# A change to a kernel

A Trainium2 kernel in raw Bass. Each change is traced through the code before it is run; then its result is given, and at the end why.

## The inputs

From the reference program:

~~~python
D_MODEL = 1024
BATCH = 1
SEQ = 512
DEPTH = 1
GRID_W = 64
N_MEM = 256
HEAD_DIM = 64
MIX_WIDTH = D_MODEL
POOL_WIDTH = MIX_WIDTH // 4
POOL_WINDOWS = (2, 4, 8, 16)
POOL_GROUP = POOL_WIDTH // len(POOL_WINDOWS)
MLSTM_WIDTH = MIX_WIDTH // 4
MLSTM_HEADS = MLSTM_WIDTH // HEAD_DIM
MLSTM_CHUNK = 128
MLSTM_CONV = 5
ATTN_Q_WIDTH = MIX_WIDTH // 2
ATTN_Q_HEADS = ATTN_Q_WIDTH // HEAD_DIM
ATTN_KV_HEADS = ATTN_Q_HEADS // 4
ATTN_KV_WIDTH = ATTN_KV_HEADS * HEAD_DIM
Q_BLOCK = 128
ROPE_THETA = 10000.0
IN_SPLITS = (POOL_WIDTH, MLSTM_WIDTH, MLSTM_WIDTH, MLSTM_WIDTH, MLSTM_WIDTH,
             2 * MLSTM_HEADS, 2 * MLSTM_HEADS, ATTN_Q_WIDTH, ATTN_KV_WIDTH, ATTN_KV_WIDTH)
IN_COLS = sum(IN_SPLITS)
CA_HEADS = 4
CA_WIDTH = D_MODEL // 2
CA_HEAD_DIM = CA_WIDTH // CA_HEADS
N_EXPERTS = 16
EC_CAPACITY_FACTOR = 2
D_FF_EXPERT = 2 * D_MODEL
EPS = 1e-6
F32 = jnp.float32
CTX_LEN = 256
MLA_HEADS = 8
MLA_NOPE = 64
MLA_ROPE = 32
MLA_V = 64
Q_LORA = 256
KV_LORA = 128
def setup_inputs(seed=0):
    out = dict(first_inputs(seed))
    for name, value in second_inputs(seed + 1).items():
        if name != "x":
            out[name + "_2"] = value
    return out
def setup_inputs(seed=0):
    import zlib
    import numpy as np
    out = dict(_drawn_inputs(seed))
    spreads = {}
    factors = {'mlstm_norm_g': 3.433,
     'q_norm_g': 8.0,
     'k_norm_g': 8.0,
     'norm_mem_g': 5.406,
     'ctx_2': 5.752,
     'b_mod_2': 8.0,
     'norm_g_2': 8.0,
     'g_cq_2': 8.0,
     'w_uq_2': 5.453,
     'g_ckv_2': 8.0,
     'rpb_2': 55.545}
    for name, (base, spread) in spreads.items():
        noise = np.random.default_rng([zlib.crc32(name.encode()), seed]).standard_normal(out[name].shape)
        drawn = base * np.exp(spread * noise) if base else spread * noise
        out[name] = jnp.asarray(drawn.astype(out[name].dtype))
    for name, factor in factors.items():
        out[name] = (out[name] * factor).astype(out[name].dtype)
    return out
~~~

## The kernel

This version passes the check below. Parts that the changes do not touch are left out, as marked.

~~~python
import math
from contextlib import ExitStack
import numpy as np
import concourse.bass as bass
from concourse import mybir
F32 = mybir.dt.float32
F32R = mybir.dt.float32r
ACT = mybir.ActivationFunctionType
ALU = mybir.AluOpType
AX = mybir.AxisListType.X
P = 128
D = 1024
KD = D // P
S = 512
T = S // P
# ... lines 16 to 21 left out
PADL = 8
# ... lines 23 to 37 left out
QK_MLA = NOPE + ROPE
Q_LORA, KV_LORA = 256, 128
NA_H, NA_KR, NA_KC = 8, 8, 16
ROPE_THETA = 10000.0
BANK = 512
NBANK = 8
# ... lines 44 to 50 stand in the diff
IN_COLS = 2064
MAIN = IN_COLS - 16
C2 = {"ckv": 0, "kb": 160, "vb": 672, "cq": 1184, "za": 1440, "qb": 1952, "zb": 2464, "ga": 2976, "gb": 4000}
C_ID, C_ONE, C_COS, C_SIN, C_IOTA, C_COS2, C_SIN2, C_END = np.cumsum([0, 128, 128, 128, 128, 64, 64, 64]).tolist()
def shape_constants():
    c = np.zeros((P, C_END), np.float32)
# ... lines 57 to 75 left out
class Banks:
# ... lines 77 to 84 left out
    def take_at(self, bank):
        if bank is None:
# ... lines 87 to 93 left out
    def at(self, g):
        return self.psum[:, g % NBANK, :]
    def acquire(self, pe, g):
        if g >= NBANK:
            pe.wait_ge(self.free_sem[g % NBANK], g // NBANK)
    def filled(self, ins, g):
        ins.then_inc(self.full_sem[g % NBANK], 1)
    def full(self, eng, g):
        eng.wait_ge(self.full_sem[g % NBANK], g // NBANK + 1)
    def release(self, ins, g):
        ins.then_inc(self.free_sem[g % NBANK], 1)
    def drained(self, eng, g):
        eng.wait_ge(self.free_sem[g % NBANK], g // NBANK + 1)
def build(nc, a, out):
    ctx = ExitStack()
    pe, act, dve, pool, sp = nc.tensor, nc.scalar, nc.vector, nc.gpsimd, nc.sync
    with ctx:
        sems = {}
        def sem(name):
            if name not in sems:
                sems[name] = ctx.enter_context(nc.semaphore(name))
            return sems[name]
        def sb(name, cols, parts=P):
            return ctx.enter_context(nc.sbuf_tensor(name, [parts, cols], F32))
        psum = ctx.enter_context(nc.psum_tensor("psum", [P, NBANK, BANK], F32))
        B = Banks(nc, ctx, psum)
# ... lines 120 to 133 left out
        taken = [0]
        def sm(n, parts=P):
            o = taken[0]
            taken[0] += n
            assert taken[0] <= SMALL
            return small[0:parts, o:o + n]
# ... lines 140 to 149 left out
        ident = const[:, C_ID:C_ID + P]
# ... lines 151 to 164 left out
        stat = sm(64)
# ... lines 166 to 177 left out
        def link(ins):
            n_dve[0] += 1
            ins.then_inc(dve_step, 1)
            dve.wait_ge(dve_step, n_dve[0])
# ... lines 182 to 223 left out
        ymixT = cut(hn_flat, 0, KD, S)
# ... lines 225 to 273 left out
        oaT = cut(slot(6), 0, 4, S)
# ... lines 275 to 288 left out
        obT = cut(hn_flat, 2048, 4, S)
# ... lines 290 to 308 left out
        def copy(eng, o, i, scale=None, bias=None):
            if eng is act:
                kw = {}
                if scale is not None:
                    kw["scale"] = scale
                if bias is not None:
                    kw["bias"] = bias
                return act.activation(o, i, ACT.Identity, **kw)
            if scale is None and bias is None:
                return dve.tensor_copy(o, i)
            if scale is None:
                return dve.tensor_scalar(o, i, bias, None, ALU.add)
            if bias is None:
                return dve.tensor_scalar(o, i, scale, None, ALU.mult)
            return dve.tensor_scalar(o, i, scale, bias, ALU.mult, ALU.add)
# ... lines 324 to 327 left out
        def rms_rows(src, dst, tiles, width, mark):
# ... lines 329 to 333 left out
            def on_act(junk=None):
                for t in range(tiles):
                    act.activation((junk or dst)[:, t, :], src[:, t, :], ACT.Square,
                                   accum_out=ss[:, t:t + 1]).then_inc(squared, 1)
                act.wait_ge(mean_ready, turn)
                act.activation(rt, ms, ACT.Sqrt).then_inc(root_ready, 1)
            def on_dve():
                dve.wait_ge(squared, rows)
                dve.tensor_scalar(ms, ss, 1.0 / width, EPS, ALU.mult, ALU.add).then_inc(mean_ready, 1)
                dve.wait_ge(root_ready, turn)
                link(dve.reciprocal(rs, rt))
                for t in range(tiles):
                    dve.tensor_scalar(dst[:, t, :], src[:, t, :], rs[:, t:t + 1], None, ALU.mult).then_inc(mark, 1)
            return on_act, on_dve
        def add_norm(groups, src, dst, mark, arrived=None):
# ... lines 349 to 353 left out
            def on_act():
                for t in range(T):
# ... lines 356 to 359 left out
                    act.activation(dst[:, t, :], src[:, t, :], ACT.Square, accum_out=ss[:, t:t + 1]).then_inc(squared, 1)
                    act.wait_ge(mean_ready, turn[0] + t + 1)
                    act.activation(rt[:, t:t + 1], ms[:, t:t + 1], ACT.Sqrt).then_inc(root_ready, 1)
            def on_dve():
                for t in range(T):
                    for n, g in enumerate(groups[2 * t:2 * t + 2]):
                        o = x_sb[:, t, n * BANK:(n + 1) * BANK]
                        B.full(dve, g)
                        B.release(dve.tensor_tensor(o, B.at(g), o, ALU.add), g)
                    dve.wait_ge(squared, turn[1] + t + 1)
                    dve.tensor_scalar(ms[:, t:t + 1], ss[:, t:t + 1], 1.0 / D, EPS, ALU.mult, ALU.add).then_inc(mean_ready, 1)
                    dve.wait_ge(root_ready, turn[0] + t + 1)
                    link(dve.reciprocal(rs[:, t:t + 1], rt[:, t:t + 1]))
                    dve.tensor_scalar(dst[:, t, :], src[:, t, :], rs[:, t:t + 1], None, ALU.mult).then_inc(mark, 1)
# ... lines 374 to 381 left out
        def turn_tiles(groups, src, mark, tiles=range(T)):
            for t, half in ((t, half) for t in tiles for half in range(2)):
                g = groups[2 * t + half]
                pe.wait_ge(mark, t + 1)
                B.acquire(pe, g)
                for k in range(4):
                    ins = pe.transpose(B.at(g)[:, k * P:(k + 1) * P], src[:, t, (4 * half + k) * P:(4 * half + k + 1) * P], ident)
                B.filled(ins, g)
        def drain_tiles(eng, groups, dst, scale, bias=None):
            for i, g in enumerate(groups):
                t, half = i // 2, i % 2
                if (half == 0) == (eng is act):
                    B.full(eng, g)
                    for k in range(4 * half, 4 * half + 4):
                        ins = copy(eng, dst[:, k, t * P:(t + 1) * P], B.at(g)[:, (k % 4) * P:(k % 4 + 1) * P],
                                   scale[:, k:k + 1], None if bias is None else bias[:, k:k + 1])
# ... lines 398 to 402 left out
        def transpose_rows(groups, src, tiles):
            per = BANK // (tiles * P)
            for i, g in enumerate(groups):
                B.acquire(pe, g)
                for k in range(i * per, (i + 1) * per):
                    for t in range(tiles):
                        o = ((k - i * per) * tiles + t) * P
                        ins = pe.transpose(B.at(g)[:, o:o + P], src[:, t, k * P:(k + 1) * P], ident)
                B.filled(ins, g)
        def drain_rows(eng, groups, tiles, dst, scale=None, bias=None):
            per = BANK // (tiles * P)
            for i, g in enumerate(groups):
                if (g % 2 == 0) == (eng is act):
                    B.full(eng, g)
                    for k in range(i * per, (i + 1) * per):
                        o = (k - i * per) * tiles * P
                        ins = copy(eng, dst[:, k, :], B.at(g)[:, o:o + tiles * P],
                                   None if scale is None else scale[:, k:k + 1],
                                   None if bias is None else bias[:, k:k + 1])
                    B.release(ins, g)
        def drain(eng, g, o, i, scale=None, bias=None):
# ... lines 424 to 449 stand in the diff
            n_scores, per_turn = SCORE_BANKS // banks_each, nkt // banks_each
            starts = [sum(segs[:i]) for i in range(nseg)]
            def score_at(u):
                o = (u % n_scores) * banks_each * BANK
                return flat[:, o:o + width]
# ... lines 455 to 477 stand in the diff
                        ins = pe.matmul(score_at(u)[:, starts[s]:starts[s] + segs[s]], q_at(heads[c][j], qt), k_at(heads[c][j], s),
                                        start=True, stop=True)
# ... lines 480 to 500 stand in the diff
            def on_pe():
                for g in entry:
# ... lines 503 to 515 stand in the diff
                        act.wait_ge(maxed, before + i + 1)
# ... lines 517 to 551 stand in the diff
                        dve.wait_ge(scored, before + i + 1)
                        if bias is None:
# ... lines 554 to 578 stand in the diff
        norm1_act, norm1_dve = add_norm([], x_sb, hn, hn_mix, arrived=[sem("x_in0"), sem("x_in1")])
        g_h1 = B.take(2 * T)
        g_gate = B.take(1)
        g_kca = B.take(2)
        g_vca = B.take(2)
        def first_turns_pe():
# ... lines 585 to 589 left out
            B.acquire(pe, g)
            pe.transpose(B.at(g)[:, 0:n_rows], rows, ident[0:n_rows, 0:n_rows])
            B.filled(pe.transpose(B.at(g)[0:2 * ML_H, P:P + 2], gate_b_rows, ident[0:2, 0:2]), g)
            turn_tiles(g_h1, hn, hn_mix)
        def columns_act():
            g = g_columns[0]
            B.full(act, g)
            act.activation(columns, B.at(g)[:, 0:n_rows], ACT.Identity)
            B.release(act.activation(gate_bias, B.at(g)[0:2 * ML_H, P:P + 2], ACT.Identity), g)
        def memory_pe():
# ... lines 600 to 602 left out
            for i, g in enumerate(g_kca):
                B.acquire(pe, g)
# ... lines 605 to 608 left out
            for m, g in enumerate(g_vca):
                B.acquire(pe, g)
# ... lines 611 to 629 left out
        def round_in_part(i):
            b, c, n, o, used = in_parts[i]
            act.wait_ge(w_in_loaded[b], 16 * len(W_IN_COLS[b]))
            if used is not None:
                B.full(act, used)
            act.activation(w_hi[:, :, o:o + n], w_in[b][:, :, c:c + n], ACT.Identity).then_inc(in_rounded, 1)
# ... lines 636 to 656 left out
        def hT_split_act():
            for g in g_h1:
                B.drained(act, g)
            act.activation(hT_hi[:], hT, ACT.Identity).then_inc(sem("hT_rounded"), 1)
# ... lines 661 to 684 left out
        def project_act():
            then = {0: (4,), 1: (5,), 3: (6,), 5: (7,)}
            for c, g in enumerate(g_chan):
# ... lines 688 to 690 left out
                dst = upad[:, c, PADL:PADL + S] if c < 2 else qkpad[:, c - 2, 2:2 + S]
# ... lines 692 to 694 left out
            for t, g in enumerate(g_akv):
                B.full(act, g)
                act.activation(ak[:, t], B.at(g)[:, 0:128].rearrange("p (h d) -> p h d", h=2),
                               ACT.Identity).then_inc(sem("ak"), 1)
# ... lines 699 to 779 left out
        def gates_act():
            act.wait_ge(sem("neg_abs_f"), 1)
            act.activation(e_f, e_f, ACT.Exp).then_inc(sem("exp_f"), 1)
            act.wait_ge(sem("exp_f"), 1)
            act.activation(l_f, e_f, ACT.Ln, bias=1.0).then_inc(sem("log_f"), 1)
        def gate_columns_act():
# ... lines 786 to 788 left out
            act.activation(gcols[:, 0:2], v[:, 0:2], ACT.Identity).then_inc(sem("gate_columns"), 1)
# ... lines 790 to 812 left out
        def mod_pool(lo, hi):
            for k in range(lo, hi):
# ... lines 815 to 826 left out
                pool.tensor_tensor(total, total, w, ALU.add).then_inc(mod_added, 1)
# ... lines 828 to 938 left out
        def mlstm_values_act(h):
            for d, g in enumerate(g_mo[h]):
                B.full(act, g)
                v = B.at(g)[:, 0:T * V_MOVE].rearrange("p (t e) -> p t e", t=T)
                act.activation((hsum, htmp)[d][:, :, h, :], v[:, :, 0:HD], ACT.Identity).then_inc(sem("ml_values"), 1)
# ... lines 944 to 947 left out
        def mlstm_pool():
            for h in range(ML_H):
                for d in range(2):
# ... lines 951 to 953 left out
                    pool.affine_select(out=v, in_=v, pattern=[[0, T], [sign, P]], compare_op=ALU.is_ge, fill=0.0,
                                       base=0, channel_multiplier=-sign).then_inc(sem(f"ml_masked{d}"), 1)
# ... lines 956 to 973 left out
        def mlstm_size_dve():
# ... lines 975 to 983 left out
            dve.reciprocal(den, size).then_inc(sem("ml_size"), 1)
# ... lines 985 to 999 left out
        def mlstm_mean_dve():
            dve.wait_ge(sem("ml_squares"), 1)
            link(dve.tensor_reduce(stat[:, 0:16].rearrange("p (t h) -> p t h", t=T), htmp, AX, ALU.add))
            dve.tensor_scalar(stat[:, 16:32], stat[:, 0:16], 1.0 / HD, EPS, ALU.mult, ALU.add).then_inc(sem("head_means"), 1)
        def mlstm_root_act():
            act.wait_ge(sem("head_means"), 2)
            act.activation(stat[:, 0:16], stat[:, 16:32], ACT.Sqrt).then_inc(sem("head_roots"), 1)
        def mlstm_recip_dve():
            dve.wait_ge(sem("head_roots"), 2)
            dve.reciprocal(stat[:, 16:32], stat[:, 0:16]).then_inc(sem("ml_recip"), 1)
# ... lines 1010 to 1012 left out
        def mlstm_out_drain(eng):
            drain_rows(eng, g_mlT, T, ymixT[:, 2:4, :])
        def rope_pairs(v, heads):
            even, odd = v[:, :, :, 0::2], v[:, :, :, 1::2]
            cos, sin = (const[:, c:c + 128].rearrange("p (t f) -> p t f", t=T).unsqueeze(2).to_broadcast([P, T, heads, 32])
                        for c in (C_COS, C_SIN))
            t0, t1 = (r[:, 0:heads, :] for r in rope_t)
            for t in range(T):
# ... lines 1021 to 1025 left out
                ins = dve.tensor_tensor(odd[:, t], odd[:, t], t0, ALU.add)
# ... lines 1027 to 1031 left out
        def heads_dve():
# ... lines 1033 to 1035 left out
            for v, heads, gn, o, name in head_groups:
                sq = sq_q[:, :, 0:heads, :]
                link(dve.tensor_tensor(sq, v, v, ALU.mult))
                link(dve.tensor_reduce(stat[:, o:o + T * heads].rearrange("p (t h) -> p t h", t=T), sq, AX, ALU.add))
            means = stat[:, 0:N_HEAD_ROWS]
            dve.tensor_scalar(means, means, 1.0 / HD, EPS, ALU.mult, ALU.add).then_inc(sem("head_means"), 1)
            dve.wait_ge(sem("head_roots"), 1)
            link(dve.reciprocal(means, means))
            dve.wait_ge(sem("head_rows_in"), 16 * 3)
            for v, heads, gn, o, name in head_groups:
                rs = stat[:, o:o + T * heads].rearrange("p (t h) -> p t h", t=T).unsqueeze(3).to_broadcast([P, T, heads, HD])
                link(dve.tensor_tensor(v, v, rs, ALU.mult))
                flat = v.rearrange("p t h d -> p (t h) d")
                link(dve.tensor_tensor(flat, flat, gn.unsqueeze(1).to_broadcast([P, T * heads, HD]), ALU.mult))
                rope_pairs(v, heads).then_inc(sem("roped"), 1)
                if name == "q":
                    dve.wait_ge(sem("roped"), 1)
        def heads_act():
            act.wait_ge(sem("head_means"), 1)
            means = stat[:, 0:N_HEAD_ROWS]
            act.activation(means, means, ACT.Sqrt).then_inc(sem("head_roots"), 1)
        def heads_pe():
            pe.wait_ge(sem("roped"), 1)
            for i, g in enumerate(g_qT):
                B.acquire(pe, g)
                for t in range(T):
                    ins = pe.transpose(B.at(g)[:, t * P:(t + 1) * P], aq[:, t, 2 * i:2 * i + 2, :].rearrange("p g d -> p (g d)"), ident)
# ... lines 1063 to 1065 left out
            B.acquire(pe, g)
            for t in range(T):
                ins = pe.transpose(B.at(g)[:, t * P:(t + 1) * P], ak[:, t].rearrange("p h d -> p (h d)"), ident)
# ... lines 1069 to 1072 left out
            drain(eng, g_kT[0], kT_at, B.at(g_kT[0]))
        def heads_ready_pe():
            for g in (*g_qT, *g_kT):
                B.drained(pe, g)
        half = lambda h: slice((h // 4) * HD, (h // 4 + 1) * HD)
        attn_pe, attn_act, attn_dve, g_attn_end = attention(
# ... lines 1079 to 1085 stand in the diff
        def add_product_pe(groups, lhs, rhs, chunks):
            for i, g in enumerate(groups):
                t, n = i // 2, i % 2
                B.acquire(pe, g)
                B.filled(product(g, B.at(g), [(lhs(k)[:, t * P:(t + 1) * P], rhs(k)[:, n * BANK:(n + 1) * BANK])
                                              for k in range(chunks)]), g)
        def out1_pe():
# ... lines 1093 to 1095 left out
            add_product_pe(g_out1, lambda k: ymixT[:, k, :], lambda k: w_out[:, k, :], KD)
# ... lines 1097 to 1103 left out
        def qca_pe():
# ... lines 1105 to 1107 left out
            for h, g in enumerate(g_qca):
                B.acquire(pe, g)
# ... lines 1110 to 1113 left out
        def split_o(i, o):
            link(dve.tensor_copy(oT_hi[:, i, :], o))
            return dve.tensor_tensor(oT_lo[:, i, :], o, oT_hi[:, i, :].bitcast(F32), ALU.subtract)
        def ca_wo_act():
            act.wait_ge(sem("ca_wo_in"), 16)
            B.full(act, g_attn_end)
            B.full(act, g_mlT[-1])
            act.activation(ca_wo_hi[:], ca_wo, ACT.Identity).then_inc(in_rounded, 1)
        def ca_wo_pool():
            pool.wait_ge(in_rounded, len(in_parts) + 1)
            pool.tensor_tensor(ca_wo_lo[:], ca_wo, ca_wo_hi[:].bitcast(F32), ALU.subtract).then_inc(in_split, 1)
        ca_pe, ca_act, ca_dve, g_ca_end = attention(
# ... lines 1126 to 1132 stand in the diff
                B.drained(pe, g)
            ca_pe()
            pe.wait_ge(in_split, len(in_parts) + 1)
            B.drained(pe, g_ca_end)
            for i, g in enumerate(g_out2):
                t, c = slice(i // 2 * P, (i // 2 + 1) * P), slice(i % 2 * BANK, (i % 2 + 1) * BANK)
                B.acquire(pe, g)
# ... lines 1140 to 1153 left out
        def route_pe():
# ... lines 1155 to 1157 left out
            B.acquire(pe, g)
# ... lines 1159 to 1168 left out
            B.acquire(pe, g)
            for t in range(T):
                ins = pe.transpose(B.at(g)[:, t * N_EXP:(t + 1) * N_EXP], logitsT[:, t * P:(t + 1) * P], ident[0:N_EXP, 0:N_EXP])
# ... lines 1172 to 1174 left out
            B.acquire(pe, g)
            for t in range(T):
                ins = pe.transpose(B.at(g)[0:N_EXP, t * P:(t + 1) * P], aff[:, t, :], ident)
# ... lines 1178 to 1181 left out
            B.acquire(pe, g)
            for t in range(T):
                ins = pe.transpose(B.at(g)[:, t * N_EXP:(t + 1) * N_EXP], slotT[:, t * P:(t + 1) * P], ident[0:N_EXP, 0:N_EXP])
# ... lines 1185 to 1191 left out
        def ctx_drain_act():
            for i, g in enumerate(g_ctx):
                B.full(act, g)
                for k in (2 * i, 2 * i + 1):
                    ins = copy(act, hcT[:, k, :], B.at(g)[:, (k % 2) * CTX:(k % 2 + 1) * CTX], mod[:, KD + k, 1:2], mod[:, k, 1:2])
                B.release(ins, g)
        def route_act():
            B.drained(act, g_logit[0])
            act.activation(aff, aff, ACT.Exp).then_inc(sem("exp_logits"), 1)
        def route_dve():
# ... lines 1202 to 1213 left out
            dve.tensor_tensor(aff, aff, stat[:, 40:44].unsqueeze(2).to_broadcast([P, T, N_EXP]), ALU.mult).then_inc(sem("aff"), 1)
# ... lines 1215 to 1268 left out
        def piece(n, p):
# ... lines 1270 to 1331 left out
        def experts_act():
            with act.Fori(0, PAIRS) as p:
# ... lines 1334 to 1338 left out
                for e in range(2):
# ... lines 1340 to 1343 left out
                    act.activation(hidT[0].rearrange("p j h c -> p (j h c)"), psum[:, TURN[0], :],
                                   ACT.Identity).then_inc(hidT_sb[0], 1)
                    y_done(act, p, e)
                    for n in range(2):
                        act.activation(ypair[e * 64:(e + 1) * 64, n * BANK:(n + 1) * BANK], psum[n * 64:(n + 1) * 64, 6, :],
                                       ACT.Identity).then_inc(y_sb, 1)
        def experts_dve():
            link(dve.memset(stat[:, 0:1], 0.0))
            dve.memset(stat[:, 1:2], 0.0).then_inc(added, 1)
            iota = const[:, C_IOTA:C_IOTA + CAP]
            with dve.Fori(0, PAIRS) as p:
# ... lines 1355 to 1379 left out
                for i, bank in enumerate(ADD_BANKS):
# ... lines 1381 to 1383 left out
                    dve.tensor_tensor(o, psum[:, bank, :], o, ALU.add).then_inc(added, 1)
# ... lines 1385 to 1404 left out
        def round_part(i, used=None):
# ... lines 1406 to 1409 left out
            act.activation(high[:], block_view(b)[:, :, c:c + n], ACT.Identity).then_inc(w_rounded, 1)
# ... lines 1411 to 1430 left out
        def two_norms_act():
            load_sqrt_act()
            for n, (i, t) in enumerate(((0, 0), (0, 1), (0, 2), (1, 0), (1, 1), (0, 3), (1, 2))):
# ... lines 1434 to 1437 left out
                act.activation(square_junk, (x_sb, hn)[i][:, t, :], ACT.Square,
                               accum_out=sums2[:, i * T + t:i * T + t + 1]).then_inc(sem("x_squared"), 1)
# ... lines 1440 to 1448 left out
        def two_norms_dve():
# ... lines 1450 to 1459 left out
            dve.tensor_scalar(means2[:, T:], means2[:, T:], 1.0 / D, EPS, ALU.mult, ALU.add).then_inc(sem("x_means"), 1)
# ... lines 1461 to 1472 left out
        def ctx_split(eng):
            if eng is act:
                act.activation(hc_hi[:], hcT, ACT.Identity).then_inc(sem("hc_rounded"), 1)
# ... lines 1476 to 1478 left out
        def x2_split(eng):
            tile = lambda v, t: v[:, :, t * P:(t + 1) * P]
            for t in range(T + 1):
                if t < T:
                    drain_tiles(eng, g_x2[2 * t:2 * t + 2], tile(h2T, t), mod[:, KD:, 0], mod[:, 0:KD, 0])
                    if eng is act:
                        for g in g_x2[2 * t:2 * t + 2]:
                            B.drained(act, g)
                        act.activation(tile(h2_hi, t), tile(h2T, t), ACT.Identity).then_inc(h2_rounded, 1)
# ... lines 1488 to 1560 left out
        def mla_up_pe():
# ... lines 1562 to 1578 left out
            for i, g in enumerate(g_q):
                t, n = i // 2, i % 2
                B.acquire(pe, g)
                B.filled(product(g, B.at(g)[:, 0:384], [(cqT[:, c, t * P:(t + 1) * P], uq[:, c, n * 384:(n + 1) * 384])
                                                       for c in range(2)]), g)
            for i, g in enumerate(g_kn):
                h, (lo, hi) = i // 2, KEY_SEGS[i % 2]
                B.acquire(pe, g)
                B.filled(product(g, B.at(g)[0:NOPE, 0:hi - lo], [(ukv[:, h, 0:NOPE], ckvT[:, lo:hi])]), g)
            for t, g in enumerate(g_va):
                B.acquire(pe, g)
# ... lines 1590 to 1592 left out
            for h, g in enumerate(g_qT2):
                B.acquire(pe, g)
                for t in range(T):
                    ins = pe.transpose(B.at(g)[0:QK_MLA, t * P:(t + 1) * P], q_tok[:, t, h, :], ident)
                B.filled(ins, g)
        def mla_up_act():
            for g, (lo, hi) in zip(g_ckvT, KEY_SEGS):
                B.full(act, g)
                B.release(copy(act, ckvT[:, lo:hi], B.at(g)[:, 0:hi - lo], g_ckv_col), g)
            for c, g in enumerate(g_cqT):
                B.full(act, g)
                B.release(copy(act, cqT[:, c, :], B.at(g), g_cq_col[:, c:c + 1]), g)
            for i, g in enumerate(g_q):
                t, n = i // 2, i % 2
                B.full(act, g)
                B.release(copy(act, q_tok[:, t, 4 * n:4 * n + 4, :], B.at(g)[:, 0:384].rearrange("p (h c) -> p h c", h=4),
                               QK_MLA ** -0.5), g)
            for i, g in enumerate(g_kn):
                h, (lo, hi) = i // 2, KEY_SEGS[i % 2]
                B.full(act, g)
                B.release(copy(act, kT_mla[0:NOPE, h, lo:hi], B.at(g)[0:NOPE, 0:hi - lo]), g)
            for h, g in enumerate(g_qT2):
                if h % 2 == 0:
                    B.full(act, g)
                    B.release(copy(act, qT_mla[:, h, :], B.at(g)[0:QK_MLA, :]), g)
        def mla_up_dve():
            for g, (lo, hi) in zip(g_krT, KEY_SEGS):
                B.full(dve, g)
                B.release(dve.tensor_copy(kT_mla[NOPE:QK_MLA, :, lo:hi],
                                          B.at(g)[0:ROPE, 0:hi - lo].unsqueeze(1).to_broadcast([ROPE, MLA_H, hi - lo])), g)
            for t in range(T):
# ... lines 1624 to 1626 left out
                c, s = (r[:, t].unsqueeze(1).to_broadcast([P, MLA_H, 2, 8]) for r in (cos2, sin2))
# ... lines 1628 to 1636 left out
        def mla_ready_pe():
            for g in (*g_krT, *g_kn, *g_qT2):
                B.drained(pe, g)
        SEG2 = [S, CTX]
        seg2 = lambda si: slice(*KEY_SEGS[si])
        pairs2 = [(2 * i, 2 * i + 1) for i in range(4)]
# ... lines 1643 to 1649 stand in the diff
        g_zb = B.take(4)
        g_vb = B.take(2 * KT2)
        last_of_block.update({BLOCK["kb"]: g_kb[-1], BLOCK["vb"]: g_vb[-1], BLOCK["qb"]: g_qb[-1], BLOCK["zb"]: g_zb[-1]})
        def na_in_pe():
            for c in range(4):
                w = part(PART["kb"] + c)
                for g, x in zip(g_kb[2 * c:2 * c + 2], (h2, (hc_hi, hc_lo))):
                    B.acquire(pe, g)
# ... lines 1658 to 1660 left out
            for i, g in enumerate(g_vb):
# ... lines 1662 to 1666 left out
                B.acquire(pe, g)
                three_passes(g, B.at(g)[:, 0:256].rearrange("p (q c) -> p q c", q=2), (high, low), tokens(t), weights_move=True)
        def na_in_drain(eng):
            if eng is act:
                for c in range(1, 4):
                    round_part(PART["kb"] + c, g_mla_end)
            for c in range(4):
                for g, (lo, hi) in zip(g_kb[2 * c:2 * c + 2], KEY_SEGS):
                    drain(eng, g, kbT[:, c, lo:hi], B.at(g)[:, 0:hi - lo])
                if eng is act:
                    round_part(PART["qb"] + c, g_kb[2 * c + 1])
            for c, g in enumerate(g_qb):
                drain(eng, g, qbT[:, c, :], B.at(g), HD ** -0.5)
                if eng is act:
                    round_part(PART["zb"] + c, g)
            if eng is act:
                for c, g in enumerate(g_zb):
                    B.full(act, g)
                    B.release(act.activation(obT[:, c, :], B.at(g), ACT.Silu), g)
# ... lines 1686 to 1690 left out
            for g in (*g_kb, *g_qb):
                B.drained(pe, g)
        odd = lambda h: slice((h % 2) * HD, (h % 2 + 1) * HD)
        def na_bias(h, qt):
            o = 6 - 2 * qt
            return na_table[:, h, o * GRID_W:(o + GRID_H) * GRID_W]
# ... lines 1697 to 1703 stand in the diff
        g_sig_of = lambda i, j: g_sig[8 * (j // 4) + 4 * i + j % 4]
        g_ya, g_yb = B.take(KD), B.take(KD)
        g_out3 = B.take(2 * T)
        out_parts = [(oaT, oa_hi[:], oa_lo[:], None, g_na_end), (obT, ob_hi[:], ob_lo[:], None, g_na_end)]
        OUT_A, OUT_B, OUT_W = {}, {}, {}
        def wab_part(i, w, w_lo, landed, groups, name):
            index = (OUT_A, OUT_B)[name == "b"]
            index[i] = len(out_parts)
            c = slice(2 * i * P, 2 * (i + 1) * P)
# ... lines 1713 to 1730 left out
        def round_out_part(i):
            whole, high, low, landed, used = out_parts[i]
            if landed is not None:
                act.wait_ge(*landed)
            if used is not None:
                B.full(act, used)
            act.activation(high, whole, ACT.Identity).then_inc(out_rounded, 1)
        def rest_of_out_parts(lo, hi):
            for i in range(lo, hi):
                whole, high, low, landed, used = out_parts[i]
                pool.wait_ge(out_rounded, i + 1)
                pool.tensor_tensor(low, whole, high.bitcast(F32), ALU.subtract).then_inc(out_split, 1)
        def y_pe():
            B.drained(pe, g_na_end)
            B.drained(pe, g_mla_end)
            for n, g in enumerate(g_sig):
                w = part(PART["g"] + n)
                B.acquire(pe, g)
                three_passes(g, B.at(g), w, h2)
            for groups, index, w_lo, x in ((g_ya, OUT_A, woa_lo, (oa_hi, oa_lo)), (g_yb, OUT_B, wob_lo, (ob_hi, ob_lo))):
                for j, g in enumerate(groups):
                    i, c = j // 2, j % 2 * P
                    pe.wait_ge(out_split, index[i] + 1)
                    B.acquire(pe, g)
                    three_passes(g, B.at(g), (wab_hi[i % 2][:, :, c:c + P], w_lo[:, :, j * P:(j + 1) * P]), x)
            for i, g in enumerate(g_out3):
                t, n = slice(i // 2 * P, (i // 2 + 1) * P), slice(i % 2 * BANK, (i % 2 + 1) * BANK)
                B.acquire(pe, g)
# ... lines 1759 to 1766 left out
        def round_y(j):
            act.wait_ge(sem("yT"), j + 1)
            act.activation(yT_hi[:, j, :], yT[:, j, :], ACT.Identity).then_inc(sem("yT_rounded"), 1)
# ... lines 1770 to 1793 left out
        def y_dve():
# ... lines 1795 to 1798 left out
            for j, g in enumerate(g_yb):
# ... lines 1800 to 1804 left out
                dve.tensor_tensor(yT[:, j, :], yT[:, j, :], sgb[:, j, :], ALU.add).then_inc(sem("yT"), 1)
# ... lines 1806 to 1808 left out
            for i, g in enumerate(g_out3):
# ... lines 1810 to 1816 left out
                dve.tensor_tensor(x_sb[:, t, c], ysum[i % 2], x_sb[:, t, c], ALU.add).then_inc(sem("x_last"), 1)
# ... lines 1818 to 1825 left out
        def last_norm_act():
            for t in range(T):
                act.wait_ge(sem("x_last"), 2 * t + 2)
                act.activation(hn[:, t, :], x_sb[:, t, :], ACT.Square, accum_out=last_stat[:, t, 0:1]).then_inc(squared, 1)
                act.wait_ge(mean_ready, last_turn[0] + t + 1)
                act.activation(last_stat[:, t, 0:1], last_stat[:, t, 1:2], ACT.Sqrt).then_inc(root_ready, 1)
        def last_norm_dve(t):
# ... lines 1833 to 1835 left out
            dve.tensor_scalar(last_stat[:, t, 1:2], last_stat[:, t, 0:1], 1.0 / D, EPS, ALU.mult, ALU.add).then_inc(mean_ready, 1)
# ... lines 1837 to 1844 left out
        def first_loads():
# ... lines 1846 to 1850 left out
            for dst, src in row_loads:
                sp.dma_start(dst, src).then_inc(sem("rows_in"), 16)
# ... lines 1853 to 1902 left out
        def na_table_build():
            pool.wait_ge(sem("fill"), 1)
            flat = na_dram.rearrange("a w c -> (a w c)").rearrange("(p r f) -> p r f", p=P, f=240)
            pool.dma_start(flat, fill[:].unsqueeze(1).to_broadcast([P, 16, 240])).then_inc(sem("na_filled"), 16)
# ... lines 1907 to 2117 left out
~~~

## The check

Each version is built for the chip and then run in the instruction-level simulator with its race detector on. The run must end, and the outputs must be finite and agree with the reference within bounds. A version can fail by a data race, a semaphore race, a deadlock, NaN or inf, wrong values, a read of memory that it has not written, or a refusal by the build. The simulator fills memory that was never written with NaN and refuses most reads of bytes that still belong to an earlier tile. The race detector takes semaphore waits and drains, with what follows from them, as order. Queue order serves between TensorE's matmuls and transposes, except in the row-tile case below; on another engine it does not order a compute instruction's write after an earlier compute instruction's read, whatever the distance. It also counts as data races, when nothing orders them, two engines on one PSUM bank and 32-partition quadrant, reads included; two matmuls from different row tiles of one tiling mode into one bank and quadrant; and two Pool instructions in which different Q7 cores both read or both write the same 16 partitions, the cores being counted from each operand's start partition. A wait on an engine's compute instruction covers its earlier compute instructions. Most reads of SBUF or PSUM bytes last written under another tensor's name are refused, padding included.

## Change 1, to the kernel above

~~~diff
--- before.py
+++ after.py
@@ -44,7 +44,7 @@
 SLOT = 4096
 NSLOT = 8
 NEG = -1e30
-SMALL = 672
+SMALL = 680
 O_LATER, LAG = 3, 3
 SCORE_BANKS, TURN_BANKS, OUT_BANK = 4, (4, 5, 6), 7
 GATE0, GATE1 = 1280, 1296
@@ -424,26 +424,28 @@
             if (g % 2 == 0) == (eng is act):
                 B.full(eng, g)
                 B.release(copy(eng, o, i, scale, bias), g)
-        def plan_attention(heads, width):
+        def plan_attention(heads, step):
             nj = len(heads[0])
             quarter = T // nj
             units = [(c, part * quarter + q, j) for c in range(len(heads)) for part in range(nj)
                      for q in range(quarter) for j in range(nj)]
             n, order, turned, n_out = len(units), [], 0, 0
-            for i in range(0, n + nj * LAG, nj):
-                order += [("S", u) for u in range(i, min(i + nj, n))]
-                while turned < min(i + nj - LAG, n) or (i + nj >= n + nj * LAG and turned < n):
+            for i in range(0, n + step * LAG, step):
+                order += [("S", u) for u in range(i, min(i + step, n))]
+                while turned < min(i + step - LAG, n) or (i + step >= n + step * LAG and turned < n):
                     order.append(("T", turned))
                     turned += 1
                 while (n_out + 1) * T + O_LATER <= turned or (turned == n and n_out < n // T):
                     order.append(("O", n_out))
                     n_out += 1
             return nj, units, order
-        units_before, turn_count = [0], [0]
-        def attention(heads, segs, q_at, k_at, v_at, dv, pbuf, ptbuf, o_out, bias=None, besides={}):
+        units_before, turns_before = [0, 0], {act: 0, dve: 0, pe: 0}
+        at_recip = sm(8)
+        def attention(heads, segs, q_at, k_at, v_at, dv, pbuf, ptbuf, o_out, step=1, late=True, turners=(act, dve), bias=None,
+                      besides={}):
             width, nseg = sum(segs), len(segs)
             nkt, np_ = width // P, len(pbuf)
-            nj, units, order = plan_attention(heads, width)
+            nj, units, order = plan_attention(heads, step)
             cols = S // nj
             flat = psum[:].rearrange("p b c -> p (b c)")
             banks_each = -(-width // BANK)
@@ -455,23 +457,33 @@
             def turn_at(m):
                 return psum[:, TURN_BANKS[m % len(TURN_BANKS)], 0:per_turn * P]
             scored, exped, maxed, normed = sem("at_scores"), sem("at_exp"), sem("at_max"), sem("at_weights")
-            turned, taken, exp_biased = sem("at_turned"), sem("at_taken"), sem("at_exp_biased")
+            turned, exp_biased = sem("at_turned"), sem("at_exp_biased")
+            taken = {act: sem("at_taken_act"), dve: sem("at_taken_dve")}
             before = units_before[0]
+            recips_done = units_before[1] // T
             units_before[0] += len(units)
+            units_before[1] += len(units) if late else 0
+            n_pieces = len(units) * banks_each
+            turner = lambda m: turners[m % len(turners)]
+            def taken_by(e, m):
+                return base[e] + sum(turner(i) is e for i in range(m + 1))
+            base = dict(turns_before)
+            turns_before[pe] += n_pieces
+            for m in range(n_pieces):
+                turns_before[turner(m)] += 1
             tmp_max = lambda i: stat[:, 32 + 2 * (i % 4):34 + 2 * (i % 4)]
             neg_max = lambda i: stat[:, 40 + i % 4:41 + i % 4]
-            sums = lambda i: stat[:, 44 + 2 * (i % 4):46 + 2 * (i % 4)]
-            recip = lambda i: stat[:, 52 + 2 * (i % 4):54 + 2 * (i % 4)]
+            sums = lambda i, si: stat[:, 44 + 8 * si + i % 8:45 + 8 * si + i % 8]
+            group_sums = lambda n, si: stat[:, 44 + 8 * si + n % 2 * T:44 + 8 * si + n % 2 * T + T]
+            group_recip = lambda n: at_recip[:, n % 2 * T:n % 2 * T + T]
             turns_at = lambda n: ptbuf[n % len(ptbuf)].rearrange("p k q -> p (k q)").rearrange(
                 "p (j k q) -> p j k q", j=nj, k=nkt)
             entry = [B.last(b) for b in range(OUT_BANK)]
             g_out = [B.take_at(OUT_BANK) for n in range(len(units) // T)]
-            turns_before = turn_count[0]
-            turn_count[0] += len(units) * banks_each
             B.next = 0
             def scores_pe(first):
                 for s in range(nseg):
-                    for u in range(first, first + nj):
+                    for u in range(first, first + step):
                         c, qt, j = units[u]
                         if s == 0 and u >= n_scores:
                             pe.wait_ge(exped, before + u - n_scores + 1)
@@ -480,21 +492,29 @@
                         if s == nseg - 1:
                             ins.then_inc(scored, 1)
             def turn_pe(u):
-                pe.wait_ge(normed, before + u + 1)
+                pe.wait_ge(*((exped, before + u + 1) if late else (normed, u + 1)))
                 for m in range(u * banks_each, (u + 1) * banks_each):
                     if m >= len(TURN_BANKS):
-                        pe.wait_ge(taken, turns_before + m - len(TURN_BANKS) + 1)
+                        e = turner(m - len(TURN_BANKS))
+                        pe.wait_ge(taken[e], taken_by(e, m - len(TURN_BANKS)))
                     for k in range(per_turn):
                         o = (m % banks_each * per_turn + k) * P
                         ins = pe.transpose(turn_at(m)[:, k * P:(k + 1) * P], pbuf[u % np_][:, o:o + P], ident)
                     ins.then_inc(turned, 1)
             def out_pe(n):
-                g = g_out[n]
-                B.acquire(pe, g)
-                pe.wait_ge(taken, turns_before + (n + 1) * T * banks_each)
+                g, c = g_out[n], units[n * T][0]
+                B.acquire(pe, g)
+                if late:
+                    pe.wait_ge(sem("at_recip"), recips_done + n + 1)
+                    for u in range(T):
+                        q, j = u // nj, u % nj
+                        pe.matmul(B.at(g)[j * dv:(j + 1) * dv, cols + q * P:cols + (q + 1) * P],
+                                  group_recip(n)[:, u:u + 1].to_broadcast([P, dv]), ident, start=True, stop=True,
+                                  skip_group_check=True)
+                for e in set(turners):
+                    pe.wait_ge(taken[e], taken_by(e, (n + 1) * T * banks_each - 1))
                 for k in range(nkt):
                     for j in range(nj):
-                        c = units[n * T][0]
                         ins = pe.matmul(B.at(g)[j * dv:(j + 1) * dv, 0:cols], v_at(heads[c][j], k),
                                         turns_at(n)[:, j, k, :], start=(k == 0), stop=(k == nkt - 1), skip_group_check=True)
                 B.filled(ins, g)
@@ -503,13 +523,22 @@
                     B.drained(pe, g)
                 for kind, i in order:
                     if kind == "S":
-                        if i % nj == 0:
+                        if i % step == 0:
                             scores_pe(i)
                     elif kind == "T":
                         turn_pe(i)
                     else:
                         out_pe(i)
-                pe.wait_ge(exped, before + len(units))
+            def take_turns(eng, u):
+                n, q, j = u // T, u % T // nj, u % nj
+                for m in range(banks_each):
+                    piece = u * banks_each + m
+                    if turner(piece) is eng:
+                        if n >= len(ptbuf):
+                            B.full(eng, g_out[n - len(ptbuf)])
+                        eng.wait_ge(turned, base[pe] + piece + 1)
+                        dst = turns_at(n)[:, j, m * per_turn:(m + 1) * per_turn, q * P:(q + 1) * P]
+                        copy(eng, dst, turn_at(piece).rearrange("p (k q) -> p k q", k=per_turn)).then_inc(taken[eng], 1)
             def on_act():
                 for kind, i in order:
                     if kind == "S":
@@ -517,35 +546,29 @@
                         p = pbuf[i % np_]
                         if bias is None:
                             if i >= np_:
-                                act.wait_ge(turned, turns_before + (i - np_ + 1) * banks_each)
-                            act.activation(p, score_at(i), ACT.Exp, bias=neg_max(i),
-                                           accum_out=sums(i)[:, 0:1]).then_inc(exped, 1)
+                                act.wait_ge(turned, base[pe] + (i - np_ + 1) * banks_each)
+                            act.activation(p, score_at(i), ACT.Exp, bias=neg_max(i), accum_out=sums(i, 0)).then_inc(exped, 1)
                         else:
                             act.activation(p[:, 0:segs[0]], p[:, 0:segs[0]], ACT.Exp, bias=neg_max(i),
-                                           accum_out=sums(i)[:, 0:1]).then_inc(exp_biased, 1)
+                                           accum_out=sums(i, 0)).then_inc(exp_biased, 1)
                             act.activation(p[:, segs[0]:], score_at(i)[:, segs[0]:], ACT.Exp, bias=neg_max(i),
-                                           accum_out=sums(i)[:, 1:2]).then_inc(exped, 1)
+                                           accum_out=sums(i, 1)).then_inc(exped, 1)
                         if (act, i) in besides:
                             besides[act, i]()
                     elif kind == "T":
-                        n, q, j = i // T, i % T // nj, i % nj
-                        if i % T == 0 and n >= len(ptbuf):
-                            B.full(act, g_out[n - len(ptbuf)])
-                        for m in range(banks_each):
-                            act.wait_ge(turned, turns_before + i * banks_each + m + 1)
-                            act.activation(turns_at(n)[:, j, m * per_turn:(m + 1) * per_turn, q * P:(q + 1) * P],
-                                           turn_at(i * banks_each + m).rearrange("p (k q) -> p k q", k=per_turn),
-                                           ACT.Identity).then_inc(taken, 1)
+                        take_turns(act, i)
             def on_dve():
                 def divide(i):
                     dve.wait_ge(exped, before + i + 1)
-                    s = sums(i)[:, 0:1]
+                    r = group_recip(i // T)[:, i % T:i % T + 1]
+                    link(dve.reciprocal(r, sums(i, 0)))
+                    dve.tensor_scalar(pbuf[i % np_], pbuf[i % np_], r, None, ALU.mult).then_inc(normed, 1)
+                def recips(n):
+                    dve.wait_ge(exped, before + (n + 1) * T)
                     if bias is not None:
-                        dve.wait_ge(exp_biased, i + 1)
-                        link(dve.tensor_tensor(recip(i)[:, 0:1], sums(i)[:, 0:1], sums(i)[:, 1:2], ALU.add))
-                        s = recip(i)[:, 0:1]
-                    link(dve.reciprocal(recip(i)[:, 1:2], s))
-                    dve.tensor_scalar(pbuf[i % np_], pbuf[i % np_], recip(i)[:, 1:2], None, ALU.mult).then_inc(normed, 1)
+                        dve.wait_ge(exp_biased, (n + 1) * T)
+                        link(dve.tensor_tensor(group_sums(n, 0), group_sums(n, 0), group_sums(n, 1), ALU.add))
+                    dve.reciprocal(group_recip(n), group_sums(n, 0)).then_inc(sem("at_recip"), 1)
                 for kind, i in order:
                     if kind == "S":
                         c, qt, j = units[i]
@@ -554,25 +577,40 @@
                             dve.tensor_reduce(neg_max(i), score_at(i), AX, ALU.max, negate=True).then_inc(maxed, 1)
                         else:
                             if i >= np_:
-                                dve.wait_ge(turned, turns_before + (i - np_ + 1) * banks_each)
+                                dve.wait_ge(turned, base[pe] + (i - np_ + 1) * banks_each)
                             link(dve.tensor_tensor_reduce(
                                 out=pbuf[i % np_][:, 0:segs[0]], in0=score_at(i)[:, 0:segs[0]],
                                 in1=bias(heads[c][j], qt), scale=1.0, scalar=NEG * 2, op0=ALU.add, op1=ALU.max,
                                 accum_out=tmp_max(i)[:, 0:1]))
                             link(dve.tensor_reduce(tmp_max(i)[:, 1:2], score_at(i)[:, segs[0]:], AX, ALU.max))
                             dve.tensor_reduce(neg_max(i), tmp_max(i), AX, ALU.max, negate=True).then_inc(maxed, 1)
-                        if i >= 1:
-                            divide(i - 1)
-                        if i == len(units) - 1:
-                            divide(i)
+                        if not late:
+                            if i >= 1:
+                                divide(i - 1)
+                            if i == len(units) - 1:
+                                divide(i)
                         if (dve, i) in besides:
                             besides[dve, i]()
-                    elif kind == "O":
+                    elif kind == "T":
+                        take_turns(dve, i)
+                        if late and i % T == T - 1:
+                            recips(i // T)
+                    else:
                         c, qt, _ = units[i * T]
                         g = g_out[i]
                         B.full(dve, g)
-                        B.release(o_out(c, slice(qt * P, qt * P + cols), B.at(g)[:, 0:cols]), g)
+                        q = slice(qt * P, qt * P + cols)
+                        if late:
+                            o_out(c, q, B.at(g)[:, cols:2 * cols], B.at(g)[:, 0:cols], g)
+                        else:
+                            B.release(o_out(c, q, B.at(g)[:, 0:cols]), g)
             return on_pe, on_act, on_dve, g_out[-1]
+        def scaled_out(dst, whole):
+            def out(c, q, r, o, g):
+                v = dst(c, q)
+                link(dve.tensor_tensor(v, r, v, ALU.mult) if whole else dve.tensor_copy(v, r))
+                B.release(dve.tensor_tensor(v, o, v, ALU.mult), g)
+            return out
         g_memT = B.take(4)
         g_columns = B.take(1)
         hn_mix = sem("hn_mix")
@@ -1079,7 +1117,7 @@
             [(i, i + 4) for i in range(4)], [S],
             lambda h, qt: qT_at[half(h), h % 4, qt * P:(qt + 1) * P], lambda h, si: kT_at[half(h), :],
             lambda h, kt: av[:, kt, half(h)], HD, p_at, pt_at,
-            lambda i, q, o: dve.tensor_copy(ymixT[:, 4 + i, q], o),
+            scaled_out(lambda i, q: ymixT[:, 4 + i, q], False), step=2,
             besides={(dve, 22): mlstm_mean_dve, (act, 23): mlstm_root_act, (dve, 24): mlstm_recip_dve})
         g_mlT = B.take(2)
         g_out1 = B.take(2 * T)
@@ -1126,7 +1164,7 @@
             [(h,) for h in range(CA_H)], [N_MEM],
             lambda h, qt: qT_ca[:, h, qt * P:(qt + 1) * P], lambda h, si: kT_ca[:, h, :],
             lambda h, kt: v_ca[:, kt, h * CA_HD:(h + 1) * CA_HD], CA_HD, p_ca, pt_ca,
-            lambda i, q, o: split_o(i, o))
+            lambda i, q, o: split_o(i, o), late=False, turners=(act,))
         g_out2 = B.take(2 * T)
         def ca_all_pe():
             for g in g_qca:
@@ -1643,7 +1681,7 @@
         mla_pe, mla_act, mla_dve, g_mla_end = attention(
             pairs2, SEG2, lambda h, qt: qT_mla[:, h, qt * P:(qt + 1) * P], lambda h, si: kT_mla[:, h, seg2(si)],
             lambda h, kt: va[:, kt, h * HD:(h + 1) * HD], HD, p_mla, pt_mla,
-            lambda i, q, o: dve.tensor_tensor(oaT[:, i, q], o, oaT[:, i, q], ALU.mult),
+            scaled_out(lambda i, q: oaT[:, i, q], True),
             besides={(act, 24): lambda: round_part(PART["kb"])})
         g_kb = B.take(4 + 4)
         g_qb = B.take(4)
@@ -1697,7 +1735,7 @@
         na_pe, na_act, na_dve, g_na_end = attention(
             pairs2, SEG2, lambda h, qt: qbT[odd(h), h // 2, qt * P:(qt + 1) * P],
             lambda h, si: kbT[odd(h), h // 2, seg2(si)], lambda h, kt: vb[:, kt, h * HD:(h + 1) * HD], HD, p_na, pt_na,
-            lambda i, q, o: dve.tensor_tensor(obT[:, i, q], o, obT[:, i, q], ALU.mult), bias=na_bias,
+            scaled_out(lambda i, q: obT[:, i, q], True), step=2, bias=na_bias,
             besides={(act, 24): lambda: round_part(PART["g"])})
         g_sig = B.take(2 * KD)
         last_of_block.update({BLOCK["g"] + b: g_sig[4 * b + 3] for b in range(4)})
~~~

### Trace

1. Hunks in order.
   - `SMALL` 672 → 680: width of `small`, 32 more bytes per partition.
   - `plan_attention`: the second parameter becomes `step`; S, T and O order.
   - `attention` head: `at_recip = sm(8)`, `units_before` a pair, `turns_before` per engine, new `step`, `late`, `turners`.
   - Semaphores `at_taken_act`, `at_taken_dve`, `at_recip`; `sums` rings in `stat` 44..51 and 52..59.
   - `turn_pe`: waits `exped` or `normed`, and a per-engine `taken`.
   - `out_pe`: reciprocal matmuls into bank 7, columns `cols`..2`cols`.
   - End of `on_pe`: the `exped` wait is removed. `take_turns` runs on both engines.
   - DVE: `divide` only when not late, otherwise `recips(n)`; `scaled_out`.
   - Four calls: attn step 2, ca `late=False` with act only, mla step 1, na step 2 with bias.

2. Space. `assert taken[0] <= SMALL` rises by 8 with an allocation of 8. Growth is 32 bytes. `stat` has 64 columns, and the highest new use is 44+8+7 = 59.

3. Plan. Step 2, n=32: i=0 gives S0 S1; i=2 gives S2 S3 T0; i=4 gives S4 S5 T1 T2. At i=36 the flush condition 38>=38 holds and T ends at 31. Step 1: i=3 gives S3 T0, and i=34 flushes. For all but the last group, O n comes once `turned` is 4n+7, so after T(4n+6); O0 follows T6 in both. All units appear once. `if i % step == 0: scores_pe(i)` emits each score once.

4. Does PE overwrite a score bank too early? u waits `exped` for u−n_scores. For mla n_scores = 4//2 = 2, so u=2 waits for exp 0. The DVE maximum precedes the exp through `maxed`. For na both DVE reads precede it too. Closed by `pe.wait_ge(exped, before + u - n_scores + 1)`.

5. Row tiles. In attn and na, j=0 and j=1 use different halves of the rows. With n_scores 4 or 2, u and u+2 keep the parity, so each bank sees only one row tile. The K=128 matmuls of bank 7 share one row tile. No conflict.

6. Turn counts. attn has 32 pieces: act 16 (even), dve 16 (odd). m=3 waits `taken[act]` >= `taken_by(act,0)` = 1; m=4 waits dve >= 1; m=31 waits for piece 28, act >= 15. ca starts from base act 16, all act, to 32. mla has 64 pieces from act 32, dve 16, pe 48. `base = dict(turns_before)` is copied before the update, so the numbers hold. Each `taken` semaphore has one incrementing engine, so no wait is met by mixed increments.

7. `normed` is now waited as u+1 without `before`. Only `divide` increments it, and only ca calls `divide`; 16 increments meet 16 waits. `exp_biased` is incremented only in na, from 0. `recips_done` is `units_before[1] // T`: 0 for attn, 8 for mla, 16 for na, matching the increments of `at_recip`.

8. The removed `pe.wait_ge(exped, before + len(units))`. Could later groups write a score bank that act still reads? The last `turn_pe(n-1)` waits `exped` for the last unit when late, or `normed`, which follows DVE's `exped` wait. The last `out_pe` waits `taken` of every turner. Banks 0..6 are free on exit.

9. `sums` ring of 8. Act writes slot i%8 again at i+8; DVE reads group n in `recips(n)` at T(4n+3). S(4n+8) follows T(4n+4) in both plans, so the `maxed` increment for 4n+8 comes after `recips(n)`. Act waits on `maxed`, which covers DVE's earlier instructions, the in-place add of na included. For RAW, DVE waits `exped` and `exp_biased` for (n+1)*4. Closed.

10. `at_recip` ring of 2. PE reads group n in O n, issued after T(4n+6), or after T31 for the last group. `recips(n+2)` comes after DVE takes odd pieces of units 4n+8.., whose `turned` wait covers the PE matmul; DVE also waited in O n with `B.full`. In ca, `divide(i+8)` rewrites the column read by `tensor_scalar` of i. DVE queue order alone does not protect that, but `link` on the reciprocal of i+1 waits for a later DVE instruction and covers it. From attn to ca, DVE's `B.full` of the last out group covers PE.

11. Reciprocal matmul. Stationary is `[P,1]` broadcast to 128×64, moving is `ident`: out[m,c] = recip[c], on partitions j*64.. and columns 256+q*128, ending at 512, the bank's end. Is the start flag harmful? The Trainium skill's PSUM page says `first_mm` clears bits over the bank and written quadrants, not data. Each j owns two quadrants. AV with k=0 clears again, later k accumulate, and no start lies between for the same j. The reciprocal columns keep their data. Both operands are SBUF. All four columns are written by `recips`, and the sums are at least about 1 because the maximum is subtracted, so there is no inf.

12. `scaled_out`. Each instruction has one PSUM input: `tensor_tensor(v, r, v)` or a copy, linked, then `tensor_tensor(v, o, v)` with the release. The PSUM page allows VectorE only one PSUM tensor input; this obeys it. The product is o·r·gate as before, and local u = q·nj + j matches the group order (2 quarters × 2 heads). The release covers the earlier read of r.

13. `take_turns` on DVE. RAW: `turned` >= base+piece+1. WAR on `ptbuf`: both engines run `B.full(eng, g_out[n - len(ptbuf)])`. For the first buffers, DVE's `turned` follows PE's `exped`, which follows act's exp and act's earlier waits. PE waits both `taken` before AV. `copy` maps to `tensor_copy` or Identity. PSUM access to one turn bank is always PE, then one reader, then PE.

14. Deadlock, mla middle trip i=20: PE S20 needs exp 18; T17 (pieces 34, 35) needs pieces 31 (dve, unit 15) and 32 (act, unit 16), both taken before S20 on those engines. The length of `p_mla` is not shown; act at S20 needs T(20−np), which is met for np of 3 or more. na, i=20: S21 needs T17 with np=4, whose pieces 34, 35 again need 31 and 32, taken before S20. With np=3, the old act order at step 2 would already block at T18's second piece, so na's np is at least 4. PE O n needs `recips(n)`, which DVE reaches at T(4n+3), before O n. Last trip: DVE takes unit 31, then `recips(7)`, then O7. No cycle.

15. `besides` in attn: DVE 22 means, act 23 root, DVE 24 reciprocal. DVE waits at 24 for act 23, which needs `maxed` 24, `turned` through T(23−np) and the earlier means. These use `stat` 0..31, apart from 32..59. `round_part` has unprinted lines; its position is unchanged by unit number.

16. `neg_max` ring of 4: DVE i waits `scored`, which follows exp i−4 or later on PE. At a new attention's start, step 8 puts all previous exps before the first score. Closed.

17. Weighing. No fault was found. The riskiest new access is the reciprocal matmul sharing bank 7 with the AV accumulation and reading `at_recip`. It is closed by `pe.wait_ge(sem("at_recip"), recips_done + n + 1)` and by start flags clearing only bits. What remains is unprinted buffer lengths and any left-out line using the old counts. The forecast is a pass.

Verdict before the run: it passes the check (chance of passing: 85 in 100).

### Result

The version passed the check. It also gave the right result on a Trainium2 chip.

## Why change 1 passed

A near version deadlocked:

~~~text
DeadlockException: Deadlock detected!
simulate(): machine quiescent with 42 timeline(s) still parked — deadlock:
  core 0 I-146: parked on SemWait { wait: SyncWait { sync_type: semaphore, id: 107, ant_name: Some("bank_full7"), wait_mode: sem_ge_imm, wait_value: Some(26), wait_reg: None }, receive_overhead_ns: 0 }
  core 0 I-2292: parked on SemWait { wait: SyncWait { sync_type: semaphore, id: 149, ant_name: Some("at_weights"), wait_mode: sem_ge_imm, wait_value: Some(33), wait_reg: None }, receive_overhead_ns: 29 }
[cut]
~~~

From that version to this one:

~~~diff
--- before.py
+++ after.py
@@ -440,5 +440,5 @@
                     n_out += 1
             return nj, units, order
-        units_before, turns_before = [0], {act: 0, dve: 0, pe: 0}
+        units_before, turns_before = [0, 0], {act: 0, dve: 0, pe: 0}
         at_recip = sm(8)
         def attention(heads, segs, q_at, k_at, v_at, dv, pbuf, ptbuf, o_out, step=1, late=True, turners=(act, dve), bias=None,
@@ -461,5 +461,7 @@
             taken = {act: sem("at_taken_act"), dve: sem("at_taken_dve")}
             before = units_before[0]
+            recips_done = units_before[1] // T
             units_before[0] += len(units)
+            units_before[1] += len(units) if late else 0
             n_pieces = len(units) * banks_each
             turner = lambda m: turners[m % len(turners)]
@@ -491,5 +493,5 @@
                             ins.then_inc(scored, 1)
             def turn_pe(u):
-                pe.wait_ge(exped if late else normed, before + u + 1)
+                pe.wait_ge(*((exped, before + u + 1) if late else (normed, u + 1)))
                 for m in range(u * banks_each, (u + 1) * banks_each):
                     if m >= len(TURN_BANKS):
@@ -504,5 +506,5 @@
                 B.acquire(pe, g)
                 if late:
-                    pe.wait_ge(sem("at_recip"), before // T + n + 1)
+                    pe.wait_ge(sem("at_recip"), recips_done + n + 1)
                     for u in range(T):
                         q, j = u // nj, u % nj
~~~

The easiest place to break was the target of a wait on a semaphore that only some of the four attentions raise. `normed` is incremented only in `divide`, which runs only for `ca` (`late=False`). `at_recip` is incremented only in `recips`, for the three late calls.

`before` counts the units of every call. After the first attention it is 32, so the near version's first `turn_pe` in `ca` waited for 33. `ca` has 16 units, so `normed` can reach at most 16. That is the message's `at_weights` wait with value 33. The parked `bank_full7` wait for 26 is likely behind it; the message does not name the cause.

This version waits `(normed, u + 1)`: 1 to 16 against 16 increments.

The same error stood in `before // T + n + 1`. At `mla`, `before` is 48, so the first wait would be 13. Eight increments exist by then, and `recips(0)` makes nine. `recips(4)` would be the thirteenth, behind turns that PE issues after that wait. That second hang was not run. `recips_done` gives 0, 8 and 16, so the waits are 1, 9 and 17 onward.

The rule is in the code: a wait's target may count only the increments that were made.

The trace in hindsight. The forecast was right. Step 7 decided it: it recounts both semaphores against their only incrementers.

Step 3: "At i=36 the flush condition 38>=38 holds and T ends at 31". The condition holds there, but T31 is already emitted at i=34, where `min(33, 32)` is 32; at i=36 nothing is left to flush. The conclusion that every unit appears once stands.

Step 14 rested on unprinted buffer lengths, and its floor of 4 for `na` on the old order having passed. Step 15 left unprinted lines of `round_part` open. The pass settles both for the simulator. The step 11 doubt about start flags in bank 7 is settled too, with a right result on the chip as well.

To carry over. When a change makes a semaphore's increments conditional per call of a shared routine, recount each wait's base from the calls that really increment it, not from a total over all calls.
